# A change to a kernel

A Trainium2 kernel in Tile. Each change is traced through the code before it is run; then its result is given, and at the end why.

## The inputs

From the reference program:

~~~python
D_MODEL = 1024
BATCH = 1
SEQ = 1024
DEPTH = 2
N_A = DEPTH // 2
N_B = DEPTH - N_A
HEAD_DIM = 64
N_MIX_HEADS = 12
N_KV_GROUPS = 2
HEADS_PER_GROUP = N_MIX_HEADS // N_KV_GROUPS
N_MEM_HEADS = 4
N_MEM = 256
L_CMP = 32
CMP_STRIDE = 16
CMP_HIDDEN = 256
L_SEL = 64
TOP_N = 16
WINDOW = 512
Q_BLOCK = 128
D_FF = 2816
CONV_WIDTH = 3
ROPE_THETA = 10000.0
EPS = 1e-6
NEG = -1e30
FORCE_BONUS = 1e4
MIX_W = N_MIX_HEADS * HEAD_DIM
MEM_W = N_MEM_HEADS * HEAD_DIM
BRANCH_KV_W = 6 * N_KV_GROUPS * HEAD_DIM
GATE_W = 3 * N_MIX_HEADS
A_IN = MIX_W + BRANCH_KV_W + GATE_W + MEM_W
B_IN = MIX_W + MEM_W
SHARED_W = 2 * MIX_W + N_MIX_HEADS
kernel_name = "yoco_nsa_fox_hybrid"
_drawn_inputs = setup_inputs
def setup_inputs(seed: int = 0) -> dict:
    key = jax.random.key(seed)
    ks = jax.random.split(key, 24)
    f32 = jnp.float32
    nrm = lambda k, shape, scale: jax.random.normal(k, shape, f32) * scale
    return {
        "x": nrm(ks[0], (BATCH, SEQ, D_MODEL), 1.0),
        "mem": nrm(ks[1], (BATCH, N_MEM, D_MODEL), 1.0),
        "attn_norm": 1.0 + nrm(ks[2], (DEPTH, D_MODEL), 0.02),
        "ffn_norm": 1.0 + nrm(ks[3], (DEPTH, D_MODEL), 0.02),
        "mem_norm": 1.0 + nrm(ks[4], (DEPTH, D_MODEL), 0.02),
        "w_mem_kv": nrm(ks[5], (DEPTH, D_MODEL, 2 * MEM_W), D_MODEL ** -0.5),
        "w_o": nrm(ks[6], (DEPTH, MIX_W + MEM_W, D_MODEL), (MIX_W + MEM_W) ** -0.5),
        "w_up": nrm(ks[7], (DEPTH, D_MODEL, 2 * D_FF), D_MODEL ** -0.5),
        "conv_w": nrm(ks[8], (DEPTH, CONV_WIDTH, 2 * D_FF), CONV_WIDTH ** -0.5),
        "conv_b": nrm(ks[9], (DEPTH, 2 * D_FF), 0.01),
        "w_down": nrm(ks[10], (DEPTH, D_FF, D_MODEL), D_FF ** -0.5),
        "a_w_in": nrm(ks[11], (N_A, D_MODEL, A_IN), D_MODEL ** -0.5),
        "a_gate_b": nrm(ks[12], (N_A, GATE_W), 0.01),
        "a_cmp_pos": nrm(ks[13], (N_A, 2, L_CMP, HEAD_DIM), 0.1),
        "a_cmp_w1": nrm(ks[14], (N_A, 2, L_CMP * HEAD_DIM, CMP_HIDDEN), (L_CMP * HEAD_DIM) ** -0.5),
        "a_cmp_b1": nrm(ks[15], (N_A, 2, CMP_HIDDEN), 0.01),
        "a_cmp_w2": nrm(ks[16], (N_A, 2, CMP_HIDDEN, HEAD_DIM), CMP_HIDDEN ** -0.5),
        "a_cmp_b2": nrm(ks[17], (N_A, 2, HEAD_DIM), 0.01),
        "b_w_in": nrm(ks[18], (N_B, D_MODEL, B_IN), D_MODEL ** -0.5),
        "kv_norm": 1.0 + nrm(ks[19], (D_MODEL,), 0.02),
        "w_kv_shared": nrm(ks[20], (D_MODEL, SHARED_W), D_MODEL ** -0.5),
        "b_fgate": 3.0 + nrm(ks[21], (N_MIX_HEADS,), 0.1),
        "final_norm": 1.0 + nrm(ks[22], (D_MODEL,), 0.02),
    }
def setup_inputs(seed=0):
    import zlib
    import numpy as np
    out = dict(_drawn_inputs(seed))
    spreads = {}
    factors = {'attn_norm': 8.0,
     'ffn_norm': 2.77,
     'mem_norm': 8.0,
     'conv_b': 5.411,
     'a_gate_b': 8.0,
     'a_cmp_b1': 8.0,
     'a_cmp_b2': 8.0,
     'kv_norm': 8.0,
     'b_fgate': 7.574,
     'final_norm': 2.82}
    for name, (base, spread) in spreads.items():
        noise = np.random.default_rng([zlib.crc32(name.encode()), seed]).standard_normal(out[name].shape)
        drawn = base * np.exp(spread * noise) if base else spread * noise
        out[name] = __import__('jax').numpy.asarray(drawn.astype(out[name].dtype))
    for name, factor in factors.items():
        out[name] = (out[name] * factor).astype(out[name].dtype)
    return out
~~~

## The kernel

This version passes the check below. Parts that the changes do not touch are left out, as marked.

~~~python
import math
from contextlib import ExitStack
import concourse.bass as bass
import concourse.tile as tile
from concourse import mybir
from concourse._compat import with_exitstack
F32 = mybir.dt.float32
F32R = mybir.dt.float32r
BF16 = mybir.dt.bfloat16
AF = mybir.ActivationFunctionType
ALU = mybir.AluOpType
AX = mybir.AxisListType
PSUM = bass.MemoryType.PSUM
DRAM = bass.MemoryType.DRAM
P = 128
D = 1024
S = 1024
NT = S // P
KT = D // P
CH = 512
NH = 12
NG = 2
NMH = 4
HD = 64
NMEM = 256
DFF = 2816
NF = DFF // P
QSC = HD ** -0.5
EPS = 1e-6
NEG = -1e30
C_ID, C_RV, C_NH, C_CAU, C_WIN, C_CMP, C_TRI, C_ONE = 0, 128, 129, 130, 258, 386, 898, 1026
C_W = 1154
def f32(ap):
    return ap.bitcast(F32)
class Trunk:
    def __init__(self, ctx, tc, a, out):
        self.tc, self.nc, self.a, self.out = tc, tc.nc, a, out
        e = ctx.enter_context
        self.cp = e(tc.tile_pool(name="cp", bufs=1))
        self.wp = e(tc.tile_pool(name="wp", bufs=1))
        self.hp = e(tc.tile_pool(name="hp", bufs=1))
# ... lines 42 to 60 stand in the diff
        return self.sb(self.wp, shape, F32, "wr", 2)
    def whl(self, shape):
        return self.sb(self.wp, shape, F32R, "wh", 4), self.sb(self.wp, shape, F32R, "wl", 4)
    def hpair(self):
        return (self.sb(self.hp, [P, KT, CH], F32R, "hT", 4), self.sb(self.hp, [P, KT, CH], F32R, "hT", 4))
    def split(self, src, hi, lo, scale=None):
        nc = self.nc
        if scale is None:
            nc.scalar.activation(hi, src, AF.Copy)
            nc.vector.tensor_tensor(lo, src, f32(hi), ALU.subtract)
        else:
            nc.scalar.activation(hi, src, AF.Copy, scale=scale)
            nc.vector.scalar_tensor_tensor(lo, src, scale, f32(hi), ALU.mult, ALU.subtract)
    def constants(self):
        nc, cp, a = self.nc, self.cp, self.a
        c = cp.tile([P, C_CAU], F32, name="consts")
# ... lines 77 to 93 stand in the diff
        nc = self.nc
        ss = self.sb(pool, [P, 2], F32, "ss", 4)
        nc.scalar.activation(junk, x, AF.Square, accum_out=ss[:, 0:1])
        nc.vector.tensor_scalar(ss[:, 1:2], ss[:, 0:1], 1.0 / D, EPS, ALU.mult, ALU.add)
        r = self.sb(pool, [P, 1], F32, "rs", 4)
        nc.gpsimd.tensor_tensor(r, ss[:, 1:2], self.nhalf, ALU.pow)
        return r
    def norm_t(self, pool, x, gb, hi, lo, o):
        nc = self.nc
        xn = self.sb(pool, [P, D], F32, "xn", 2)
        r = self.rstd(pool, x, xn)
        if gb is None:
            nc.vector.tensor_scalar(xn, x, r, None, ALU.mult)
# ... lines 107 to 113 stand in the diff
            self.split(pt, hi[:, b * 4:(b + 1) * 4, o:o + P], lo[:, b * 4:(b + 1) * 4, o:o + P])
    def mm3(self, out, lt, rt, first, last):
        (lh, ll), (rh, rl) = lt, rt
        mm = self.nc.tensor.matmul
        mm(out, lh, rh, start=first, stop=False)
        mm(out, lh, rl, start=False, stop=False)
        mm(out, ll, rh, start=False, stop=last)
    def proj_t(self, wcol, h, chunks=2):
        a = self.psa()
        for c in range(chunks):
            for kt in range(KT):
                self.mm3(a[:, c * CH:(c + 1) * CH], wcol(kt), (h[c][0][:, kt, :], h[c][1][:, kt, :]), kt == 0, kt == KT - 1)
        return a
    def proj_c(self, ps, wcol, h, c):
        for kt in range(KT):
# ... lines 129 to 131 left out
    def load_cols(self, w, c0, width=P):
        raw = self.wraw([P, KT, width])
        self.nc.sync.dma_start(raw, w[:, c0:c0 + width].rearrange("(k p) n -> p k n", p=P))
        hi, lo = self.whl([P, KT, width])
        self.split(raw, hi, lo)
        return lambda kt: (hi[:, kt, :], lo[:, kt, :])
    def load_rows(self, w, k0, nk, cols, gcol=None):
        width = sum(n for _, n in cols)
        raw = self.wraw([P, nk, width])
        o = 0
        for c0, n in cols:
            self.nc.sync.dma_start(raw[:, :, o:o + n], w[k0 * P:(k0 + nk) * P, c0:c0 + n].rearrange("(k p) n -> p k n", p=P))
            o += n
        hi, lo = self.whl([P, nk, width])
        if gcol is None:
            self.split(raw, hi, lo)
        else:
            for k in range(nk):
                g = gcol[:, k0 + k:k0 + k + 1]
                self.nc.scalar.activation(hi[:, k, :], raw[:, k, :], AF.Identity, scale=g)
                self.nc.vector.scalar_tensor_tensor(lo[:, k, :], raw[:, k, :], g, f32(hi[:, k, :]), ALU.mult, ALU.subtract)
        return hi, lo
    def load_block(self, w, cols, gcol=None, step=2):
        tiles = [self.load_rows(w, k0, min(step, KT - k0), cols, gcol) for k0 in range(0, KT, step)]
        def at(kt, c0, n):
            hi, lo = tiles[kt // step]
            return hi[:, kt % step, c0:c0 + n], lo[:, kt % step, c0:c0 + n]
# ... lines 159 to 188 stand in the diff
        self.split(v, st[:, :, 0, :], st[:, :, 1, :])
        self.nc.sync.dma_start(dst, f32(st).rearrange("p h s d -> p h (s d)"))
    @staticmethod
    def groups(br):
        out, cur, off = [], [], 0
        for ii in sorted(br["spans"]):
            n = br["spans"][ii][1] - br["spans"][ii][0]
            if off % CH and off // CH != (off + n - 1) // CH:
                off = (off // CH + 1) * CH
            if off + n > 2 * CH:
                out.append(cur)
                cur, off = [], 0
            cur.append((ii, off, n))
            off += n
        return out + [cur]
    def score(self, it):
        nc, br, s = self.nc, it["br"], self.psa()
        it["s"] = s
        for ii, o, n in it["grp"]:
            k0, k1, masks = br["spans"][ii]
            b0 = o
            while b0 < o + n:
                b1 = min(o + n, (b0 // CH + 1) * CH)
                ms = [(mo, mk) for mo, mk in masks if b0 <= o + mo < b1]
# ... lines 213 to 230 left out
    def exponent(self, ap, it):
        nc, br, s = self.nc, it["br"], it["s"]
        tag, width, bufs = br["p"]
# ... lines 234 to 260 left out
    def turn_p(self, ap, st):
        nc, br, kb = self.nc, st["br"], st["br"]["kb"]
        tp = self.psb()
        for x, ii in enumerate(st["iis"]):
            o = st["j"] * kb - br["spans"][ii][0]
            nc.tensor.transpose(tp[0:kb, x * P:(x + 1) * P], br["pt"][ii][:, o:o + kb], self.ident)
        w = len(st["iis"]) * P
        t = self.sb(ap, [P, 2, CH], F32R, "pt", self.n_pt)
        st["src"], st["t"] = tp[0:kb, 0:w], t[0:kb, :, 0:w]
        nc.scalar.activation(st["t"][:, 0, :], st["src"], AF.Copy)
    def lower_p(self, st):
        self.nc.vector.tensor_tensor(st["t"][:, 1, :], st["src"], f32(st["t"][:, 0, :]), ALU.subtract)
    def value(self, st):
        u, iis = st["u"], st["iis"]
        if st["lo"]:
            u["o"] = self.psb()
        cols = slice(iis[0] * P, (iis[-1] + 1) * P)
# ... lines 278 to 284 stand in the diff
            u["start"] = len(steps)
            steps += self.value_steps(u)
        for k, u in enumerate(units):
            its = []
            for br in u["branches"]:
                gs = self.groups(br)
                its += [{"u": u, "br": br, "grp": g, "first": i == 0, "last": i == len(gs) - 1} for i, g in enumerate(gs)]
            its[0]["load"] = True
            lo = units[k - 1]["start"] - lead if k else -len(its) - lead
            span = u["start"] - lead - lo if k else len(its)
            for i, it in enumerate(its):
                it["at"] = max(lo + span * i // len(its), at.get(k - 1, -10 ** 9))
            at[k] = its[-1]["at"]
            items += its
        n_fill = units[-spare]["start"] if spare else len(steps)
        total, owed, done = sum(n for _, n, _ in work), 0.0, set()
        work = [[name, gen] for name, _, gen in work]
# ... lines 302 to 307 left out
        def advance():
            nonlocal total
            total -= 1
            if next(work[0][1], 0) == 0:
                done.add(work.pop(0)[0])
# ... lines 313 to 322 left out
        def finish(k, u):
# ... lines 324 to 328 left out
            after(k + 2, "exp", lambda: self.nc.scalar.activation(ot[:, 0, :], bt, AF.Copy))
            def out():
                self.nc.vector.tensor_tensor(ot[:, 1, :], bt, f32(ot[:, 0, :]), ALU.subtract)
                for i in range(2):
                    self.nc.sync.dma_start(u["dst"][c][i, h * HD:(h + 1) * HD, :], f32(ot[:, i, :]))
            after(k + 3, "max", out)
        first = min(it["at"] for it in items)
        for k in range(first, len(steps) + lag + 4):
# ... lines 337 to 339 left out
                self.turn_p(ap, st)
            run(k, "exp")
            if st:
                self.lower_p(st)
# ... lines 344 to 349 stand in the diff
                    owed -= 1
                    advance()
            if 0 <= k - lag < len(steps):
                self.value(steps[k - lag])
                if "hi" in steps[k - lag]:
                    finish(k, steps[k - lag]["u"])
        assert not work and not later
# ... lines 357 to 359 left out
    def mem_units(self, ap, qd, kv, od, tags, need, on):
        nc = self.nc
        kd, vd = kv
        for h in range(NMH):
            kv = {}
            for c in range(2):
                br = {"spans": {ii: (0, NMEM, []) for ii in range(4)}, "kb": P, "gate": None, "p": tags[c], "on": on}
                def load(h=h, c=c, br=br, kv=kv):
                    if c == 0:
                        kk = self.sb(ap, [P, NMEM], F32R, "mk", 1)
                        for i in range(2):
                            nc.sync.dma_start(f32(kk[i * HD:(i + 1) * HD, :]), kd[i, h * HD:(h + 1) * HD, :])
                        v = self.sb(ap, [P, 2, P], F32R, "mv", 1)
                        nc.sync.dma_start(f32(v), vd[:, h, :].rearrange("(t p) d -> p t d", p=P))
                        kv["k"], kv["v"] = kk, v
                    q = [self.sb(ap, [P, CH], F32R, f"qq{i}", self.n_q if i else 2) for i in range(2)]
                    for i in range(2):
                        for x in range(2):
                            p0 = (i ^ x) * HD
                            nc.sync.dma_start(f32(q[x][p0:p0 + HD, :]), qd[i, h * HD:(h + 1) * HD, c * CH:(c + 1) * CH])
                    v = kv["v"]
                    br.update(q=q, k=(kv["k"], kv["k"]), v=lambda j: v[:, j, :])
                yield {"branches": [br], "load": load, "needs": [need(h)], "at": (NH + h, c), "dst": od}
    def rope_cols(self, w, cols):
        x = [self.whl([P, KT, P]) for _ in range(2)]
        for b in range(2):
# ... lines 386 to 391 left out
            for s in range(2):
                hi = x[s][0][:, b * 4:(b + 1) * 4, :].rearrange("p k (h f) -> p k h f", h=4)
                lo = x[s][1][:, b * 4:(b + 1) * 4, :].rearrange("p k (h f) -> p k h f", h=4)
                self.split(rv[:, :, :, s, :], hi, lo)
        return [lambda kt, hi=hi, lo=lo: (hi[:, kt, :], lo[:, kt, :]) for hi, lo in x]
    def rope_proj(self, pool, h, w, cols, dst, r0, scale):
        nc = self.nc
        ws = self.rope_cols(w, cols)
        for c in range(2):
            s = slice(c * CH, (c + 1) * CH)
            cos = self.sb(pool, [P, CH], F32, "cos", 1)
# ... lines 403 to 415 stand in the diff
                nc.vector.tensor_tensor(t, x2, tb, ALU.mult)
                nc.gpsimd.tensor_tensor(r, r, t, op)
                st = self.sb(pool, [P, 2, CH], F32R, "st", 2)
                self.split(r, st[:, 0, :], st[:, 1, :], scale)
                for i in range(2):
# ... lines 421 to 440 stand in the diff
            ls = slice(hf * 8, (hf + 1) * 8)
            nc.vector.memset(u[:, :, :, 63:64], 0.0)
            for g in range(NG):
                gs = slice(g * HD, (g + 1) * HD)
                blk = ps[gs, :].rearrange("p (n l two) -> p l n two", two=2, l=8)
                for par in range(2):
# ... lines 447 to 452 stand in the diff
            for i in range(4):
                l = b * 4 + i
                self.mm3(h1, (uh[:, l, :], ul[:, l, :]), (hi[:, i, :], lo[:, i, :]), l == 0, l == 15)
        bb = self.sb(pool, [P, 256 + HD], F32, "cb", 1)
        nc.sync.dma_start(bb[:, 0:256], a["a_cmp_b1"][0, kind:kind + 1, :].to_broadcast([P, 256]))
        nc.sync.dma_start(bb[:, 256:], a["a_cmp_b2"][0, kind:kind + 1, :].to_broadcast([P, HD]))
# ... lines 459 to 464 stand in the diff
        th = self.sb(pool, [P, 2, 2, P], F32R, "cth", 1)
        self.split(tp, th[:, 0], th[:, 1])
        w2 = self.sb(pool, [P, 2, HD], F32, "cw2", 1)
# ... lines 468 to 482 stand in the diff
        self.qm0 = self.dp.tile([2, NMH * HD, S], F32, name="qm0")
        self.gates = self.cp.tile([P, NT, NH * 3], F32, name="gates")
# ... lines 485 to 503 stand in the diff
                    self.mm3(ps, (hh[:, kt, o:o + P], hl[:, kt, o:o + P]), wv(kt, 0, 292), kt == 0, kt == KT - 1)
# ... lines 505 to 540 stand in the diff
    def load_o(self, od):
        oT = []
        for c in range(2):
            pair = self.hpair()
            for kt in range(KT):
                for i in range(2):
# ... lines 547 to 564 stand in the diff
    def units0(self, ap, od):
        nc = self.nc
        t_s, t_w, t_c = [("ps0", 1280, 1), ("ps1", 3328, 1)], [("pw0", 1280, 1), ("pw1", 2560, 1)], ("pc", 256, 2)
        for g in range(NG):
            kk, vv = {}, {}
            vc = self.vc[:, g].rearrange("n s d -> n (s d)")
            for h in range(g * 6, g * 6 + 6):
                for c in range(2):
                    sp_c = {ii: (0, 64, [(0, self.m_cmp[:, (c * 4 + ii) * 64:(c * 4 + ii + 1) * 64])]) for ii in range(4)}
                    sp_w = {}
                    for ii in range(4):
                        i = c * 4 + ii
                        k0 = max(0, i - 4) * P
                        sp_w[ii] = (k0, (i + 1) * P, [(i * P - k0, self.m_cau)] + ([(0, self.m_win)] if i >= 4 else []))
                    brs = [{"spans": self.causal(c, self.m_cau), "kb": P, "p": t_s[c], "on": "pool"},
                           {"spans": sp_w, "kb": P, "p": t_w[c], "on": "pool"},
                           {"spans": sp_c, "kb": 64, "p": t_c, "on": "pool"}]
                    def load(g=g, h=h, c=c, kk=kk, vv=vv, vc=vc, brs=brs):
                        if not kk:
                            for b in range(2):
                                kk[b] = self.sb(ap, [P, S], F32R, "kk", 2)
                                for i in range(2):
                                    for half in range(2):
                                        p0, r0 = i * HD + half * 32, (b * NG + g) * 32
                                        nc.sync.dma_start(f32(kk[b][p0:p0 + 32, :]), self.kd0[i, half, r0:r0 + 32, :])
                                vt = self.sb(ap, [P, NT, P], F32R, "vv", 2)
                                nc.sync.dma_start(f32(vt), self.vd0[:, b * NG + g, :].rearrange("(t p) d -> p t d", p=P))
                                vv[b] = vt
                        q = [self.sb(ap, [P, CH], F32R, f"qq{i}", self.n_q if i else 2) for i in range(2)]
                        for i in range(2):
                            for half in range(2):
                                for x in range(2):
                                    p0 = (i ^ x) * HD + half * 32
                                    nc.sync.dma_start(f32(q[x][p0:p0 + 32, :]), self.qd0[i, half, h * 32:(h + 1) * 32, c * CH:(c + 1) * CH])
                        gt = self.sb(ap, [P, 3, 4], F32, "gt", 2)
                        nc.vector.tensor_copy(gt, self.gates[:, c * 4:(c + 1) * 4, h * 3:(h + 1) * 3].rearrange("p t b -> p b t"))
                        if c == 0:
                            nc.vector.tensor_tensor(gt[:, 0, 0:1], gt[:, 0, 0:1], self.rv, ALU.mult)
# ... lines 603 to 615 stand in the diff
                    self.mm3(ps, (oh[:, kt, o:o + P], ol[:, kt, o:o + P]), w(kt, 0, CH), kt == 0, kt == KT - 1)
                xs = self.x[:, t, n * CH:(n + 1) * CH]
                nc.vector.tensor_tensor(xs, ps, xs, ALU.add)
    def conv_cols(self, pool, l):
        nc, a = self.nc, self.a
        cw = pool.tile([P, 4, 2 * NF], F32, name=f"cw{l}")
        for b in range(2):
# ... lines 623 to 627 left out
            tp = self.psb()[:, 0:88]
            nc.tensor.transpose(tp, raw, self.ident[0:88, 0:88])
            nc.vector.tensor_copy(cw[:, b * 2:b * 2 + 2, :].rearrange("p j m -> p (j m)"), tp)
        return cw
    def ffn(self, l):
        nc, a, tc = self.nc, self.a, self.tc
        with tc.tile_pool(name=f"f{l}", bufs=1) as pool:
            cw = self.conv_cols(pool, l)
            gb = self.gain(pool, a["ffn_norm"][l:l + 1, :])
# ... lines 637 to 640 left out
            def pair(m):
                ws = [self.load_cols(w_up, m * P), self.load_cols(w_up, DFF + m * P)]
                ps = [self.psa() for _ in range(2)]
# ... lines 644 to 648 left out
                for s in range(2):
                    i = m + s * NF
                    u = self.sb(pool, [P, S], F32, "u", 3)
                    nc.scalar.activation(u, ps[s], AF.Identity, bias=cw[:, 3, i:i + 1], scale=cw[:, 2, i:i + 1])
                    nc.vector.scalar_tensor_tensor(u[:, 1:], ps[s][:, :S - 1], cw[:, 1, i:i + 1], u[:, 1:], ALU.mult, ALU.add)
                    nc.vector.scalar_tensor_tensor(u[:, 2:], ps[s][:, :S - 2], cw[:, 0, i:i + 1], u[:, 2:], ALU.mult, ALU.add)
                    us.append(u)
                nc.scalar.activation(us[0], us[0], AF.Silu)
                nc.vector.tensor_tensor(us[0], us[0], us[1], ALU.mult)
                gh = self.sb(pool, [P, S], F32R, "gh", 3)
                gl = self.sb(pool, [P, S], F32R, "gl", 3)
                self.split(us[0], gh, gl)
                return gh, gl
            def down(m0, gs):
                ws = []
                for m in range(m0, m0 + len(gs)):
                    hi, lo = self.load_rows(w_down, m, 1, [(0, D)])
# ... lines 666 to 672 stand in the diff
                        xs = self.x[:, t, n * CH:(n + 1) * CH]
                        nc.vector.tensor_tensor(xs, ps, xs, ALU.add)
            G = 2
            for m0 in range(0, NF, G):
                down(m0, [pair(m) for m in range(m0, m0 + G)])
    def layer1_norm(self):
        self.xd = self.dp.tile([S, D], F32, name="xd")
        h = [self.hpair() for _ in range(2)]
        with self.tc.tile_pool(name="l1n", bufs=1) as pool:
            for t in range(NT):
                self.nc.sync.dma_start(self.xd[t * P:(t + 1) * P, :], self.x[:, t, :])
                self.norm_t(pool, self.x[:, t, :], None, h[t // 4][0], h[t // 4][1], (t % 4) * P)
        return h
    def layer1_proj(self, h):
# ... lines 687 to 689 left out
        self.qd1 = self.dp.tile([2, (NH + NMH) * HD, S], F32, name="qd1")
        self.vd1 = self.dp.tile([S, NH, 2 * HD], F32, name="vd1")
        self.dd = self.dp.tile([4, NH, S], F32, name="dd")
        with tc.tile_pool(name="l1p", bufs=1) as pool:
            graw = pool.tile([16, P], F32, name="graw")
            nc.sync.dma_start(graw[0:8, :], a["kv_norm"].rearrange("(k p) -> k p", p=P))
            nc.sync.dma_start(graw[8:16, :], a["attn_norm"][1].rearrange("(k p) -> k p", p=P))
            tp = self.psb()[:, 0:16]
            nc.tensor.transpose(tp, graw, self.ident[0:16, 0:16])
            gc = self.cp.tile([P, 16], F32, name="gc")
            nc.vector.tensor_copy(gc, tp)
            fb = pool.tile([P, NH], F32, name="fb")
            nc.sync.dma_start(fb, a["b_fgate"].rearrange("(o n) -> o n", o=1).to_broadcast([P, NH]))
            z = pool.tile([P, NT, NH], F32, name="z")
# ... lines 704 to 710 stand in the diff
                        self.mm3(ps, (hh[:, kt, o:o + P], hl[:, kt, o:o + P]), w(kt, 0, 390), kt == 0, kt == KT - 1)
                    st = self.sb(pool, [P, 7, 2, HD], F32R, "sv1", 2)
                    if n == 0:
                        v = ps[:, 0:384].rearrange("p (h d) -> p h d", d=HD)
                        self.split(v, st[:, 0:6, 0, :], st[:, 0:6, 1, :])
                        self.split(ps[:, 384:390], st[:, 6, 0, 0:6], st[:, 6, 1, 0:6])
# ... lines 717 to 719 left out
                    else:
                        self.split(ps[:, 0:58], st[:, 0, 0, 6:64], st[:, 0, 1, 6:64])
                        v = ps[:, 58:378].rearrange("p (h d) -> p h d", d=HD)
                        self.split(v, st[:, 1:6, 0, :], st[:, 1:6, 1, :])
# ... lines 724 to 729 left out
    def forget(self, pool, z):
# ... lines 731 to 758 left out
        for b in range(2):
            tp = self.psb()[0:NH, :]
# ... lines 761 to 766 left out
        for i in range(4):
            nc.sync.dma_start(self.dd[i], f32(rows[i]))
    def layer1_attn(self, h, gc):
        od = self.o_dram(1)
        wkv, wq = self.a["w_kv_shared"], self.a["b_w_in"][0]
        self.n_pt, self.n_q = 3, 1
        with self.tc.tile_pool(name="l1a", bufs=1) as ap:
            def proj(w, g, dst, m, scale):
                at = self.load_block(w, [(m * P, P)], g, 8)
                yield from self.plain_proj(ap, h, lambda kt: at(kt, 0, P), dst, m, scale)
            def k(m):
                return ("k", m), 9, proj(wkv, gc[:, 0:8], self.kd1, m, None)
            def q(m):
                return ("q", m), 9, proj(wq, gc[:, 8:16], self.qd1, m, QSC)
            work = [k(0), q(0), q(6), k(1), q(1), k(2), q(2), q(7)]
# ... lines 782 to 788 stand in the diff
            self.attention(ap, units, work, 5)
        return self.load_o(od)
    def units1(self, ap, od):
        nc = self.nc
        t_s = [("ps0", 1280, 2), ("ps1", 3328, 2)]
        qx = [ap.tile([P, CH], F32R, name=f"qx{i}") for i in range(2)]
        ky = [ap.tile([P, S], F32R, name=f"ky{i}") for i in range(2)]
        one = self.dp.tile([2, S], F32, name="one")
        for r in range(2):
            for j in range(8):
                nc.sync.dma_start(one[r:r + 1, j * P:(j + 1) * P], self.a["consts"][0:1, C_ONE:])
# ... lines 800 to 804 left out
        for h in range(NH):
            kv = {}
            for c in range(2):
                br = {"spans": self.causal(c, self.m_cau), "kb": P, "gate": None, "p": t_s[c], "on": "dve"}
                def load(h=h, c=c, kv=kv, br=br):
                    hs, cs = slice(h * HD, (h + 1) * HD), slice(c * CH, (c + 1) * CH)
                    kx, x = ky[h % 2], qx[c]
                    if c == 0:
                        kk = self.sb(ap, [P, S], F32R, "kk", 2)
# ... lines 814 to 828 left out
    def final(self):
        nc, a, tc = self.nc, self.a, self.tc
        with tc.tile_pool(name="fin", bufs=1) as pool:
            gb = self.gain(pool, a["final_norm"].rearrange("(o n) -> o n", o=1))
            for t in range(NT):
                xn = self.sb(pool, [P, D], F32, "xn", 3)
                r = self.rstd(pool, self.x[:, t, :], xn)
                nc.vector.scalar_tensor_tensor(xn, self.x[:, t, :], r, gb, ALU.mult, ALU.mult)
                nc.sync.dma_start(self.out[0, t * P:(t + 1) * P, :], xn)
    def dump(self):
        for t in range(NT):
            self.nc.sync.dma_start(self.out[0, t * P:(t + 1) * P, :], self.x[:, t, :])
    def residual(self, pool, src):
        self.x = pool.tile([P, NT, D], F32, name="x")
        for t in range(NT):
            self.nc.sync.dma_start(self.x[:, t, :], src[t * P:(t + 1) * P, :])
# ... lines 845 to 851 stand in the diff
            if stop == "o0":
                return self.dump()
            self.ffn(0)
            if stop == "f0":
                return self.dump()
            h = self.layer1_norm()
        oT = self.layer1_attn(*self.layer1_proj(h))
        with tc.tile_pool(name="x1", bufs=1) as xp:
            self.residual(xp, self.xd)
            self.out_proj(1, oT)
# ... lines 862 to 868 left out
def shape_constants():
# ... lines 870 to 891 left out
    return {"consts": c, "rope": np.ascontiguousarray(np.tile(rope, (1, 4, 1))), "rope_cmp": np.concatenate([rc, rc], 0)}
# ... lines 893 to 911 left out
~~~

## The check

Each version is built for the chip and then run in the instruction-level simulator with its race detector on. The run must end, and the outputs must be finite and agree with the reference within bounds. A version can fail by a data race, a semaphore race, a deadlock, NaN or inf, wrong values, a read of memory that it has not written, or a refusal by the build. The simulator fills memory that was never written with NaN and refuses most reads of bytes that still belong to an earlier tile. Tile gives a tile its slot at its first write; tiles of one tag take their slots in the order in which the code first writes them, while other ready work may be reordered; a deadlock over slots is found when the kernel is built. The race detector takes semaphore waits and drains, with what follows from them, as order. Queue order serves between TensorE's matmuls and transposes, except in the row-tile case below; on another engine it does not order a compute instruction's write after an earlier compute instruction's read, whatever the distance. It also counts as data races, when nothing orders them, two engines on one PSUM bank and 32-partition quadrant, reads included; two matmuls from different row tiles of one tiling mode into one bank and quadrant; and two Pool instructions in which different Q7 cores both read or both write the same 16 partitions, the cores being counted from each operand's start partition. A wait on an engine's compute instruction covers its earlier compute instructions. Most reads of SBUF or PSUM bytes last written under another tensor's name are refused, padding included.

## Change 1, to the kernel above

~~~diff
--- before.py
+++ after.py
@@ -42,19 +42,13 @@
         self.pp = e(tc.tile_pool(name="pp", bufs=1, space=PSUM))
         self.dp = e(tc.tile_pool(name="dp", bufs=1, space=DRAM))
         self.uid = 0
-        self.turn = 0
     def nm(self, s):
         self.uid += 1
         return f"{s}_{self.uid}"
     def psa(self):
         return self.pp.tile([P, 2 * CH], F32, tag="psa", name=self.nm("psa"), bufs=2)
     def psb(self):
-        return self.pp.tile([P, CH], F32, tag="psb", name=self.nm("psb"), bufs=3)
-    def psp(self):
-        return self.pp.tile([P, CH], F32, tag="psp", name=self.nm("psp"), bufs=1)
-    def psd(self):
-        self.turn = (self.turn + 1) % 4
-        return self.psp() if self.turn == 3 else self.psb()
+        return self.pp.tile([P, CH], F32, tag="psb", name=self.nm("psb"), bufs=4)
     def sb(self, pool, shape, dtype, tag, bufs):
         return pool.tile(shape, dtype, tag=tag, name=self.nm(tag), bufs=bufs)
     def wraw(self, shape):
@@ -77,17 +71,17 @@
         nc.sync.dma_start(c, a["consts"][:, 0:C_CAU])
         self.ident = c[:, C_ID:C_ID + P]
         self.rv = c[:, C_RV:C_RV + 1]
-        cb = cp.tile([P, C_TRI - C_CAU], BF16, name="constb")
         self.identb = cp.tile([P, P], BF16, name="identb")
         nc.vector.tensor_copy(self.identb, self.ident)
-        with self.tc.tile_pool(name="cm", bufs=1) as pool:
-            m = pool.tile([P, C_TRI - C_CAU], F32, name="masks")
-            nc.sync.dma_start(m, a["consts"][:, C_CAU:C_TRI])
-            nc.vector.tensor_copy(cb, m)
+        self.cb = cp.tile([P, C_TRI - C_CAU], BF16, name="constb")
+        self.nhalf = c[:, C_NH:C_NH + 1]
+    def masks(self, pool):
+        m, cb = pool.tile([P, C_TRI - C_CAU], F32, name="masks"), self.cb
+        self.nc.sync.dma_start(m, self.a["consts"][:, C_CAU:C_TRI])
+        self.nc.vector.tensor_copy(cb, m)
         self.m_cau, self.m_win, self.m_cmp = cb[:, 0:P], cb[:, P:2 * P], cb[:, 2 * P:]
-        self.nhalf = c[:, C_NH:C_NH + 1]
-    def gain(self, pool, row):
-        g = self.sb(pool, [P, D], F32, "gb", 1)
+    def gain(self, pool, row, bufs=1):
+        g = self.sb(pool, [P, D], F32, "gb", bufs)
         self.nc.sync.dma_start(g, row.to_broadcast([P, D]))
         return g
     def rstd(self, pool, x, junk):
@@ -107,7 +101,7 @@
         else:
             nc.vector.scalar_tensor_tensor(xn, x, r, gb, ALU.mult, ALU.mult)
         for b in range(2):
-            pt = self.psd().rearrange("p (k t) -> p k t", k=4)
+            pt = self.psb().rearrange("p (k t) -> p k t", k=4)
             for k in range(4):
                 kt = b * 4 + k
                 nc.tensor.transpose(pt[:, k, :], xn[:, kt * P:(kt + 1) * P], self.ident)
@@ -159,30 +153,33 @@
         return at
     def mem_kv(self, pool, l):
         nc, a = self.nc, self.a
-        gb = self.gain(pool, a["mem_norm"][l:l + 1, :])
-        mh = self.sb(pool, [P, KT, NMEM], F32R, "m8", 2)
-        ml = self.sb(pool, [P, KT, NMEM], F32R, "m8", 2)
+        gb = self.gain(pool, a["mem_norm"][l:l + 1, :], 2)
+        mh = self.sb(pool, [P, KT, NMEM], F32R, "m8", 4)
+        ml = self.sb(pool, [P, KT, NMEM], F32R, "m8", 4)
         for t in range(NMEM // P):
             xl = self.sb(pool, [P, D], F32, "xl", 2)
             nc.sync.dma_start(xl, a["mem"][0, t * P:(t + 1) * P, :])
             self.norm_t(pool, xl, gb, mh, ml, t * P)
+            yield
         w = self.load_block(a["w_mem_kv"][l], [(0, 512)])
         kd = self.dp.tile([2, NMH * HD, NMEM], F32, name=f"kmem{l}")
         vd = self.dp.tile([NMEM, NMH, 2 * HD], F32, name=f"vmem{l}")
+        self.mem.append((kd, vd))
         for m in range(2):
-            ps = self.psd()[:, 0:NMEM]
+            ps = self.psb()[:, 0:NMEM]
             for kt in range(KT):
                 self.mm3(ps, w(kt, m * P, P), (mh[:, kt, :], ml[:, kt, :]), kt == 0, kt == KT - 1)
             st = self.sb(pool, [P, 2, NMEM], F32R, "st", 2)
             self.split(ps, st[:, 0, :], st[:, 1, :])
             for i in range(2):
                 nc.sync.dma_start(kd[i, m * P:(m + 1) * P, :], f32(st[:, i, :]))
+            yield
         for t in range(NMEM // P):
-            ps = self.psd()[:, 0:NMEM]
+            ps = self.psb()[:, 0:NMEM]
             for kt in range(KT):
                 self.mm3(ps, (mh[:, kt, t * P:(t + 1) * P], ml[:, kt, t * P:(t + 1) * P]), w(kt, 256, 256), kt == 0, kt == KT - 1)
             self.store_v(pool, ps, vd[t * P:(t + 1) * P], NMH)
-        return kd, vd
+            yield
     def store_v(self, pool, ps, dst, nh):
         st = self.sb(pool, [P, nh, 2, HD], F32R, "sv", 2)
         v = ps.rearrange("p (h d) -> p h d", d=HD)
@@ -278,7 +275,7 @@
         for i in range(2):
             self.nc.tensor.matmul(u["o"][:, cols], st["br"]["v"](st["j"]), st["t"][:, i, :],
                                   start=st["lo"] and i == 0, stop="hi" in st and i == 1)
-    def attention(self, ap, units, work, spare, lead=3, lag=2):
+    def attention(self, ap, units, work, spare, lead=3, lag=2, lead_work=2):
         units = list(units)
         steps, items, at = [], [], {}
         for k, u in enumerate(units):
@@ -344,6 +341,10 @@
             run(k, "norm")
             while items and items[0]["at"] <= k:
                 begin(k, items.pop(0))
+            if k < 0 and lead_work and items:
+                for _ in range(lead_work):
+                    if work:
+                        advance()
             if st and k < n_fill:
                 owed += max(total, 0) / (n_fill - k)
                 while owed >= 1 and work:
@@ -403,13 +404,13 @@
             sin = self.sb(pool, [P, CH], F32, "sin", 1)
             for i, tb in enumerate((cos, sin)):
                 nc.sync.dma_start(tb, self.a["rope"][i, :, s])
-            x1 = self.psp()
+            x1 = self.psb()
             yield from self.proj_c(x1, ws[0], h, c)
             r1 = self.sb(pool, [P, CH], F32, "rt0", 1)
             r2 = self.sb(pool, [P, CH], F32, "rt1", 1)
             nc.vector.tensor_tensor(r1, x1, cos, ALU.mult)
             nc.vector.tensor_tensor(r2, x1, sin, ALU.mult)
-            x2 = self.psp()
+            x2 = self.psb()
             yield from self.proj_c(x2, ws[1], h, c)
             for half, (r, tb, op) in enumerate(((r1, sin, ALU.subtract), (r2, cos, ALU.add))):
                 t = self.sb(pool, [P, CH], F32, "rt2", 1)
@@ -421,20 +422,22 @@
                     nc.sync.dma_start(dst[i, half, r0:r0 + P, s], f32(st[:, i, :]))
     def plain_proj(self, pool, h, wcol, dst, m, scale=None):
         for c in range(2):
-            ps = self.psp()
+            ps = self.psb()
             yield from self.proj_c(ps, wcol, h, c)
             st = self.sb(pool, [P, 2, CH], F32R, "st", 2)
             self.split(ps, st[:, 0, :], st[:, 1, :], scale)
             for i in range(2):
                 self.nc.sync.dma_start(dst[i, m * P:(m + 1) * P, c * CH:(c + 1) * CH], f32(st[:, i, :]))
-    def compress(self, pool, kind, ps, k):
+    def compress(self, pool, h, w, kind, ct):
         nc, a = self.nc, self.a
+        ps = self.proj_t(self.load_cols(w, 768 + kind * P), h)
+        yield
         pos = self.sb(pool, [P, 32], F32, "cpos", 1)
         with nc.allow_non_contiguous_dma(reason="small"):
             for g in range(NG):
                 nc.sync.dma_start(pos[g * HD:(g + 1) * HD, :], a["a_cmp_pos"][0, kind].rearrange("l d -> d l"))
-        uh = self.sb(pool, [P, 16, NG * 64], F32R, "m8", 2)
-        ul = self.sb(pool, [P, 16, NG * 64], F32R, "m8", 2)
+        uh = self.sb(pool, [P, 16, NG * 64], F32R, "m8", 4)
+        ul = self.sb(pool, [P, 16, NG * 64], F32R, "m8", 4)
         posv = pos.rearrange("p (l two) -> p l two", two=2)
         for hf in range(2):
             u = self.sb(pool, [P, 8, NG, 64], F32, "cu", 1)
@@ -447,6 +450,7 @@
                     nc.vector.tensor_tensor(u[par * HD:(par + 1) * HD, :, g, 0:63], blk[:, :, hf:hf + 63, par],
                                             posv[gs, ls, par:par + 1].to_broadcast([HD, 8, 63]), ALU.add)
             self.split(u.rearrange("p l g n -> p l (g n)"), uh[:, ls, :], ul[:, ls, :])
+        yield
         h1 = self.psb()[:, 0:256]
         for b in range(4):
             hi, lo = self.load_rows(a["a_cmp_w1"][0, kind], b * 4, 4, [(0, 256)])
@@ -459,6 +463,7 @@
         h1s = self.sb(pool, [P, 256], F32, "ch", 1)
         nc.vector.tensor_tensor(h1s, h1, bb[:, 0:256], ALU.add)
         nc.scalar.activation(h1s, h1s, AF.Gelu_apprx_tanh)
+        yield
         tp = self.psb()[:, 0:256].rearrange("p (k n) -> p k n", k=2)
         for k2 in range(2):
             nc.tensor.transpose(tp[:, k2, :], h1s[:, k2 * P:(k2 + 1) * P], self.ident)
@@ -468,15 +473,41 @@
         nc.sync.dma_start(w2, a["a_cmp_w2"][0, kind].rearrange("(k p) n -> p k n", p=P))
         w2s = self.sb(pool, [P, 2, 2, HD], F32R, "cw2s", 1)
         self.split(w2, w2s[:, 0], w2s[:, 1])
+        yield
         o = self.psb()[:, 0:HD]
         for k2 in range(2):
             self.mm3(o, (th[:, 0, k2, :], th[:, 1, k2, :]), (w2s[:, 0, k2, :], w2s[:, 1, k2, :]), k2 == 0, k2 == 1)
         res = self.sb(pool, [P, HD], F32, "cres", 2)
         nc.vector.tensor_tensor(res, o, bb[:, 256:], ALU.add)
-        return res
-    def layer0_proj(self):
+        yield
+        if kind == 0:
+            dup = pool.tile([P, 2, HD], F32, name="cdup")
+            t = pool.tile([P, 4, 32], F32, name="crt")
+            k1, k2 = res[:, 0:32], res[:, 32:64]
+            nc.vector.tensor_tensor(t[:, 0], k1, ct[:, 0], ALU.mult)
+            nc.vector.tensor_tensor(t[:, 1], k2, ct[:, 1], ALU.mult)
+            nc.vector.tensor_tensor(t[:, 2], k2, ct[:, 0], ALU.mult)
+            nc.vector.tensor_tensor(t[:, 3], k1, ct[:, 1], ALU.mult)
+            for d in range(2):
+                nc.vector.tensor_tensor(dup[:, d, 0:32], t[:, 0], t[:, 1], ALU.subtract)
+                nc.vector.tensor_tensor(dup[:, d, 32:64], t[:, 2], t[:, 3], ALU.add)
+            yield
+            tp = self.psb()[:, 0:P]
+            nc.tensor.transpose(tp, dup.rearrange("p d f -> p (d f)"), self.ident)
+            kv = tp.rearrange("p (g n) -> p g n", g=NG)
+            kh = pool.tile([P, NG, 64], F32R, name="kh")
+            nc.scalar.activation(kh, kv, AF.Copy)
+            nc.vector.tensor_copy(self.kc[0:HD], f32(kh[0:HD]))
+            nc.vector.tensor_tensor(self.kc[HD:], kv[HD:], f32(kh[HD:]), ALU.subtract)
+        else:
+            for g in range(NG):
+                vf = pool.tile([64, HD], F32, tag="vf", name=f"vf{g}", bufs=2)
+                nc.vector.tensor_copy(vf, res[g * 64:(g + 1) * 64, :])
+                self.split(vf, self.vc[:, g, 0, :], self.vc[:, g, 1, :])
+    def layer0_proj(self, cpool):
         nc, a, tc = self.nc, self.a, self.tc
         w = a["a_w_in"][0]
+        self.mem = []
         self.qd0 = self.dp.tile([2, 2, NH * 32, S], F32, name="qd0")
         self.kd0 = self.dp.tile([2, 2, 4 * 32, S], F32, name="kd0")
         self.vd0 = self.dp.tile([S, 4, 2 * HD], F32, name="vd0")
@@ -485,19 +516,24 @@
         self.kc = self.cp.tile([P, NG, 64], F32R, name="kc")
         self.vc = self.cp.tile([64, NG, 2, HD], F32R, name="vc")
         with tc.tile_pool(name="l0p", bufs=1) as pool:
-            gb = self.gain(pool, a["attn_norm"][0:1, :])
             h = [self.hpair() for _ in range(2)]
-            for t in range(NT):
-                xl = self.sb(pool, [P, D], F32, "xl", 2)
-                nc.sync.dma_start(xl, a["x"][0, t * P:(t + 1) * P, :])
-                self.norm_t(pool, xl, gb, h[t // 4][0], h[t // 4][1], (t % 4) * P)
+            xs = []
+            def load_x(t):
+                xs.append(self.sb(pool, [P, D], F32, "xl", 2))
+                nc.sync.dma_start(xs[t], a["x"][0, t * P:(t + 1) * P, :])
+            def norm(t):
+                self.norm_t(pool, xs[t], gb, h[t // 4][0], h[t // 4][1], (t % 4) * P)
+            load_x(0)
+            gb = self.gain(pool, a["attn_norm"][0:1, :], 2)
+            wv = self.load_block(w, [(1152, 128), (1408, 164)])
             gbias = pool.tile([P, NH * 3], F32, name="gbias")
             nc.sync.dma_start(gbias, a["a_gate_b"].to_broadcast([P, NH * 3]))
-            ct = pool.tile([P, 2, 32], F32, name="ct")
-            nc.sync.dma_start(ct, a["rope_cmp"])
-            wv = self.load_block(w, [(1152, 128), (1408, 164)])
+            norm(0)
             for t in range(NT):
-                ps = self.psd()[:, 0:292]
+                if t + 1 < NT:
+                    load_x(t + 1)
+                    norm(t + 1)
+                ps = self.psb()[:, 0:292]
                 hh, hl = h[t // 4]
                 o = (t % 4) * P
                 for kt in range(KT):
@@ -505,36 +541,20 @@
                 self.store_v(pool, ps[:, 0:256], self.vd0[t * P:(t + 1) * P], 4)
                 nc.vector.tensor_tensor(self.gates[:, t, :], ps[:, 256:292], gbias, ALU.add)
             nc.scalar.activation(self.gates, self.gates, AF.Sigmoid)
-            for _ in self.rope_proj(pool, h, w, [(1024, 128), (1280, 128)], self.kd0, 0, None):
-                pass
-            self.mem0 = self.mem_kv(pool, 0)
-            for kind in range(2):
-                ps = self.proj_t(self.load_cols(w, 768 + kind * P), h)
-                res = self.compress(pool, kind, ps, kind)
-                if kind == 0:
-                    dup = pool.tile([P, 2, HD], F32, name="cdup")
-                    t = pool.tile([P, 4, 32], F32, name="crt")
-                    k1, k2 = res[:, 0:32], res[:, 32:64]
-                    nc.vector.tensor_tensor(t[:, 0], k1, ct[:, 0], ALU.mult)
-                    nc.vector.tensor_tensor(t[:, 1], k2, ct[:, 1], ALU.mult)
-                    nc.vector.tensor_tensor(t[:, 2], k2, ct[:, 0], ALU.mult)
-                    nc.vector.tensor_tensor(t[:, 3], k1, ct[:, 1], ALU.mult)
-                    for d in range(2):
-                        nc.vector.tensor_tensor(dup[:, d, 0:32], t[:, 0], t[:, 1], ALU.subtract)
-                        nc.vector.tensor_tensor(dup[:, d, 32:64], t[:, 2], t[:, 3], ALU.add)
-                    tp = self.psb()[:, 0:P]
-                    nc.tensor.transpose(tp, dup.rearrange("p d f -> p (d f)"), self.ident)
-                    kv = tp.rearrange("p (g n) -> p g n", g=NG)
-                    kh = pool.tile([P, NG, 64], F32R, name="kh")
-                    nc.scalar.activation(kh, kv, AF.Copy)
-                    nc.vector.tensor_copy(self.kc[0:HD], f32(kh[0:HD]))
-                    nc.vector.tensor_tensor(self.kc[HD:], kv[HD:], f32(kh[HD:]), ALU.subtract)
-                else:
-                    for g in range(NG):
-                        vf = pool.tile([64, HD], F32, tag="vf", name=f"vf{g}", bufs=2)
-                        nc.vector.tensor_copy(vf, res[g * 64:(g + 1) * 64, :])
-                        self.split(vf, self.vc[:, g, 0, :], self.vc[:, g, 1, :])
-            self.mem1 = self.mem_kv(pool, 1)
+            self.masks(pool)
+            ct = pool.tile([P, 2, 32], F32, name="ct")
+            nc.sync.dma_start(ct, a["rope_cmp"])
+            comp = [self.compress(pool, h, w, kind, ct) for kind in range(2)]
+            mems = [self.mem_kv(pool, l) for l in range(2)]
+            keys = self.rope_proj(cpool, h, w, [(1024, 128), (1280, 128)], self.kd0, 0, None)
+            first = self.rope_proj(cpool, h, w, [(0, 256)], self.qd0, 0, QSC)
+            order = "kk c kkkk m kkkk d m kkkkkkk cc mm d c qq m dd n mm qq n c qq n d qq n cc qq n d qq nn cc qq dd qqqqqqq"
+            gens = {"k": keys, "q": first, "c": comp[0], "d": comp[1], "m": mems[0], "n": mems[1]}
+            for name in order.replace(" ", ""):
+                next(gens[name], None)
+            for g in (comp[0], comp[1], mems[0], mems[1], first):
+                for _ in g:
+                    pass
         return h
     def o_dram(self, l):
         return [self.dp.tile([2, NH * HD + NMH * HD, CH], F32, name=f"o{l}_{c}") for c in range(2)]
@@ -547,18 +567,21 @@
                     self.nc.sync.dma_start(f32(pair[i][:, kt, :]), od[c][i, kt * P:(kt + 1) * P, :])
             oT.append(pair)
         return oT
-    def layer0_attn(self, h):
+    def layer0(self):
+        with self.tc.tile_pool(name="l0c", bufs=1) as cpool:
+            return self.layer0_attn(cpool, self.layer0_proj(cpool))
+    def layer0_attn(self, cpool, h):
         od = self.o_dram(0)
         w = self.a["a_w_in"][0]
         self.n_pt, self.n_q = 3, 2
         with self.tc.tile_pool(name="l0a", bufs=1) as ap:
             def mem_q(m):
-                yield from self.plain_proj(ap, h, self.load_cols(w, 1572 + m * P), self.qm0, m, QSC)
-            work = [(("q", b), 17, self.rope_proj(ap, h, w, [(b * 256, 256)], self.qd0, b * P, QSC)) for b in range(3)]
+                yield from self.plain_proj(cpool, h, self.load_cols(w, 1572 + m * P), self.qm0, m, QSC)
+            work = [(("q", b), 17, self.rope_proj(cpool, h, w, [(b * 256, 256)], self.qd0, b * P, QSC)) for b in (1, 2)]
             work += [(("m", m), 9, mem_q(m)) for m in range(2)]
-            work = [work[i] for i in (0, 1, 3, 2, 4)]
+            work = [work[i] for i in (0, 2, 1, 3)]
             nsa = list(self.units0(ap, od))
-            mem = list(self.mem_units(ap, self.qm0, self.mem0, od, [("pw0", 1280, 1)] * 2, lambda h: ("m", h // 2), "pool"))
+            mem = list(self.mem_units(ap, self.qm0, self.mem[0], od, [("pw0", 1280, 1)] * 2, lambda h: ("m", h // 2), "pool"))
             units = nsa[:12] + mem[0:2] + nsa[12:16] + mem[2:4] + nsa[16:20] + mem[4:6] + nsa[20:22] + mem[6:8] + nsa[22:]
             self.attention(ap, units, work, 6)
         return self.load_o(od)
@@ -603,13 +626,13 @@
                         for b in range(2):
                             brs[b].update(q=q, k=(kk[b], kk[b]), v=lambda j, v=vv[b]: v[:, j, :], gate=gt[:, 1 + b, :])
                         brs[2].update(q=q, k=(self.kc[:, g, :], self.kc[:, g, :]), v=lambda j: vc, gate=gt[:, 0, :])
-                    yield {"branches": brs, "load": load, "needs": [("q", h // 4)], "at": (h, c), "dst": od}
+                    yield {"branches": brs, "load": load, "needs": [("q", h // 4)] if h >= 4 else [], "at": (h, c), "dst": od}
     def out_proj(self, l, oT):
         nc, a = self.nc, self.a
         for n in range(2):
             w = self.load_block(a["w_o"][l], [(n * CH, CH)])
             for t in range(NT):
-                ps = self.psd()
+                ps = self.psb()
                 oh, ol = oT[t // 4]
                 o = (t % 4) * P
                 for kt in range(KT):
@@ -666,7 +689,7 @@
                     ws.append((hi[:, 0, :], lo[:, 0, :]))
                 for t in range(NT):
                     for n in range(2):
-                        ps = self.psd()
+                        ps = self.psb()
                         for k, ((gh, gl), (wh, wl)) in enumerate(zip(gs, ws)):
                             self.mm3(ps, (gh[:, t * P:(t + 1) * P], gl[:, t * P:(t + 1) * P]),
                                      (wh[:, n * CH:(n + 1) * CH], wl[:, n * CH:(n + 1) * CH]), k == 0, k == len(gs) - 1)
@@ -704,7 +727,7 @@
             for n in range(2):
                 w = self.load_block(wkv, [(768 + n * 390, 390)], gc[:, 0:8])
                 for t in range(NT):
-                    ps = self.psd()[:, 0:390]
+                    ps = self.psb()[:, 0:390]
                     hh, hl = h[t // 4]
                     o = (t % 4) * P
                     for kt in range(KT):
@@ -782,7 +805,7 @@
             for m in range(3, 6):
                 work += [k(m), q(m)]
             fox = list(self.units1(ap, od))
-            mem = list(self.mem_units(ap, self.qd1[:, NH * HD:, :], self.mem1, od, [("ps0", 1280, 2)] * 2, lambda h: ("q", 6 + h // 2), "dve"))
+            mem = list(self.mem_units(ap, self.qd1[:, NH * HD:, :], self.mem[1], od, [("ps0", 1280, 2)] * 2, lambda h: ("q", 6 + h // 2), "dve"))
             units = []
             for i in range(6):
                 units += fox[4 * i:4 * i + 4] + (mem[2 * i:2 * i + 2] if i < 4 else [])
@@ -845,7 +868,7 @@
     def run(self, stop=None):
         a, tc = self.a, self.tc
         self.constants()
-        oT = self.layer0_attn(self.layer0_proj())
+        oT = self.layer0()
         with tc.tile_pool(name="x0", bufs=1) as xp:
             self.residual(xp, a["x"][0])
             self.out_proj(0, oT)
~~~

### Trace

1. Diff, in order.
 - `psp`, `psd` go and `psb` gets `bufs=4`; every former user of those two now takes `psb`.
 - `constants` keeps `constb`; a new `masks(pool)` fills it. `gain` takes `bufs`.
 - `mem_kv` becomes a generator: `m8` 4 slots, `gb` 2, result appended to `self.mem`.
 - `attention` gets `lead_work=2`, advancing work at k < 0.
 - `rope_proj`, `plain_proj` use `psb`.
 - `compress` becomes a generator that holds the projection, the rope of the compressed key and the `kc`/`vc` writes.
 - `layer0_proj(cpool)` prefetches `xl`, then steps six generators by the string `order`.
 - `layer0` wraps both phases in pool `l0c`; the first query block leaves `work`, and `needs` is empty for h < 4.
 - `mem0`/`mem1` become `self.mem[0]`/`[1]`; `run` calls `layer0`.

2. PSUM banks. `psa` is [128, 1024] fp32, 4 KiB, so 2 banks × 2 slots = 4. `psb` is one bank × 4 = 4. The total is 8, and the Trainium skill's PSUM page gives 8 banks per partition. It fits.

3. SBUF in the new `l0p` phase, in bytes per partition.
 - `cp`: 544 + 256 + 1536 + 1152 + 512 + 1024 + 64 = 5088.
 - `wp`: 2×4096 + 4×4096 + 4×4096 = 40960, taking the partly unprinted `wr` use at 4096.
 - `hp`: 4 × 16384 = 65536.
 - `l0c`: cos, sin, rt0, rt1, rt2 at 2048 each, plus `st` 2×4096 = 18432.
 - `l0p`: xl, xn, gb 24576; m8 32768; st and sv 8192; ss, rs 256; gbias, ct 416; masks 3072; cpos 128; cu 4096; cb 1280; ch 1024; cth 2048; cw2 512; cw2s 1024; cres, cdup, crt, kh, vf 2560; sum 81952.
 - Total 211968 against about 208 KiB (the SBUF page's usable figure). About 1 KiB remains, so no refusal follows here.

4. Are `m_cau`, `m_win`, `m_cmp` set before use? `self.masks(pool)` runs in `layer0_proj`, and `units0` reads them afterwards in `layer0_attn`. `constb` is written whole by `tensor_copy(cb, m)`. Closed.

5. Is `self.mem[0]` layer 0? `self.mem.append((kd, vd))` executes on each generator's third `next`. `m` reaches its third call in "cc mm"; `n` reaches its third later, in "c qq n". The order is right.

6. Do `keys` and `first` collide on the one-slot tags cos, sin, rt0, rt1? Work counts say 17 calls exhaust a `rope_proj` (four `proj_c` runs with 4 yields each, plus the last call). The k's are 2 + 4 + 4 + 7 = 17 and all precede the first q. Closed.

7. Which generators hold `wh`/`wl` slots across a yield? `whl` gives `"wh", 4` and `"wl", 4`.
 - `rope_proj`: `x = [self.whl([P, KT, P]) for _ in range(2)]`, 2 slots until its last `proj_c`.
 - `compress`: 1 slot in `load_cols`, then four tiles in turn at h1, each used before the yield.
 - `mem_kv`: `load_block(..., [(0, 512)])` with `step=2` makes KT/2 = 4 tiles, all four slots, read by every product through the sixth call.

8. `m` by hand. Calls 1 and 2 are the two norms. Call 3 loads the four tiles and does m = 0; call 4 does m = 1; calls 5 and 6 do the values, `w(kt, 256, 256)` for kt 0..7, so all four tiles are read there. The string: "m" (1), "m" (2), "mm" (3, 4), then "d c qq", then "m" (5), then "dd n", then "mm" (6, 7).

9. At "qq" the first `next` of `first` runs `ws = self.rope_cols(w, cols)`, which writes two new `wh` and two new `wl` tiles. The four slots of each tag hold `m`'s weights: `keys` ended before, and the h1 blocks of `c` ran in "cc" before "mm". No slot frees until `m`'s call 6, which the code writes after these. Is that only a delay, since other ready work may be moved ahead?

10. `m`'s call 5 needs `ps = self.psb()[:, 0:NMEM]`. In the code `first` takes `x1 = self.psb()` in its first call, ahead of it. Tiles of one tag are first written in code order, so call 5's `ps` cannot be written until x1 has been. The first write of x1 is a matmul on `ws[0]`, which is split into the `wh` tile that has no slot. The cycle: x1 needs `wh`; `wh` needs the last reads of `m`'s weights; those reads write `psb` tiles that come after x1. Four free PSUM banks do not help, since the order and not the count blocks. No other `wh` tile can be released.

11. A second place: `n`'s third call, in "c qq n", loads four `wh` tiles when q has made 6 of 17 calls and holds two. Six are wanted of four. Here `n`'s first product on kt = 0 can start, so its `psb` is first written, but it stays open for kt 4..7. The `psb` tiles of n's calls 3 to 6 then come to fill the four banks ahead of q's last x2, which q needs before releasing its weights. This blocks too, independently of step 10.

12. Remaining places. With `needs` empty for h < 4, q block 0 is drained within `order`, whose 21 q's exceed the 17 calls, so `qd0` rows 0..127 of each half precede their loads. In `attention`, the held `psb` tiles are the projection, up to two outputs and one `tp`, four in all; the finishing lines are left out in part, so nothing more rests on this. `nc.vector.tensor_tensor(self.kc[HD:], kv[HD:], f32(kh[HD:]), ...)` has one PSUM input, legal by the PSUM page.

13. Ranking. The slot cycle of steps 9 and 10 stands on every schedule that keeps first writes of a tag in order, and it is met when the kernel is built, before any run. Step 11 would be met only later. The forecast is a deadlock over the `wh`/`wl` slots; the doubt left is the scheduler's freedom over `psb` order.

Verdict before the run: it deadlocks (chance of passing: 10 in 100).

### Result

The version deadlocked.

~~~text
DeadlockException: Deadlock detected!
Tile cb_200_1232 (needed by I-1233, InstDMACopy from kernel.py::461) is waiting for a slot of tag 'cb' of pool 'l0p' (bufs=1); all of that tag's slots are held by cb_149_973.
Tile cw2s_205_1246 (needed by I-1247, InstActivation from kernel.py::63) is waiting for a slot of tag 'cw2s' of pool 'l0p' (bufs=1); all of that tag's slots are held by cw2s_175_1094.
Tile sin_252_1506 (needed by I-1508, InstDMACopy from kernel.py::406) is waiting for a slot of tag 'sin' of pool 'l0c' (bufs=1); all of that tag's slots are held by sin_183_1114.
Tile cos_251_1505 (needed by I-1507, InstDMACopy from kernel.py::406) is waiting for a slot of tag 'cos' of pool 'l0c' (bufs=1); all of that tag's slots are held by cos_182_1113.
Tile wh_176_1097 (needed by I-1103, InstActivation from kernel.py::63) is waiting for a slot of tag 'wh' of pool 'wp' (bufs=4); all of that tag's slots are held by wh_152_981, wh_155_987, wh_158_993, wh_161_999.
Tile wr_188_1160 (needed by I-1161, InstDMACopy from kernel.py::137) is waiting for a slot of tag 'wr' of pool 'wp' (bufs=2); all of that tag's slots are held by wr_180_1101, wr_181_1107.
If the tiles on a line above must be live at the same time, raise bufs= for their tag or give some of them another tag.
  line 931, in kernel: with tile.TileContext(nc) as tc:
~~~

## Trying a fix

Steps 9 and 10 found the `wh` half: wh_176 is the first query block's, and wh_152, 155, 158, 161 are `m`'s four tiles. The `cb` line shows a second cycle. cb_149 is written in `c`'s call 3 and read until call 5; `order` places `d`'s calls 3 and 4 ("dd") earlier. cb_200 waits for call 5, whose `o = self.psb()` follows `d`'s `tp`, which needs `h1s`, hence cb_200. cw2s_205 waits for call 5 too, but `d`'s `tp` does not need it. A repair must let `m` and `n` each finish their products with no other `wh` demand; putting `d`'s call 3 after `c`'s call 5 removes the `cb` cycle. About 1 KiB of SBUF is left, so more 4 KiB slots do not fit; the string alone can supply both, step 11 included.

~~~diff
--- before.py
+++ after.py
@@ -549,5 +549,5 @@
             keys = self.rope_proj(cpool, h, w, [(1024, 128), (1280, 128)], self.kd0, 0, None)
             first = self.rope_proj(cpool, h, w, [(0, 256)], self.qd0, 0, QSC)
-            order = "kk c kkkk m kkkk d m kkkkkkk cc mm d c qq m dd n mm qq n c qq n d qq n cc qq n d qq nn cc qq dd qqqqqqq"
+            order = "kk c kkkk m kkkk d m kkkkkkk cc mm d c mm c nn c nn c nnn qq dd qqqq d qqqq d qqqqqqq"
             gens = {"k": keys, "q": first, "c": comp[0], "d": comp[1], "m": mems[0], "n": mems[1]}
             for name in order.replace(" ", ""):
~~~

`m`'s four weight tiles now end at its call 6, `n`'s likewise before the first q, and q's two leave two for `d`'s blocks. `m8` peaks at four, `psa` at two, and cb, cth and cw2s pass from `c` to `d` after `c`'s call 5. Each tag then has a slot in code order. The remaining risk is the attention phase, where `lead_work` and the shared `psb` rest partly on left-out lines, and the tight SBUF total. Chance of passing: 83 in 100.

The patched version passed the check.

The patched version passed, so `order` alone cures the deadlock, the build's refusal; it was not run on a chip. The two halves of the new order were not tested apart. "A repair must let `m` and `n` each finish their products with no other `wh` demand" is too strong: what must be kept out is a `wh` demand that finds no free slot and whose `psb` tile comes ahead of one that those products still have to write. The patch gives up interleaving the first query block with `m` and `n`, keeping it with `d`.

## Why change 1 failed

The deciding rule is the check's: tiles of one tag are first written in code order, and a slot is free only after the last use of its tile. A held tile whose last reader writes or reads a later `psb` tile therefore cannot be waited for by the first write of an earlier one. Before the change `mem_kv` ran whole, the key projection was drained by its own loop, and `compress` finished one kind before the next, so no two of them held slots across each other's calls.

On a chip. The build stops while the instructions are being ordered, so no program exists and nothing reaches a chip.

The trace in hindsight. The forecast was right, and by the reported cause. Steps 9 and 10 decided it, and the result settles step 13's doubt about freedom over `psb` order. Step 12 left the one-slot tags `cb` and `cw2s` untraced, which the message also lists. It also missed a further place of the `wh` cycle: `d`'s call 3, in "dd", wants `wh` tiles for its `h1` while `m` holds all four, and `h1` comes ahead of the `psb` tile of `m`'s call 6. Step 11's fault was not run alone; the patched version lacks it, since `n` makes all its products before the first q. The pass bears out steps 2 and 3: PSUM and SBUF fit. Step 6's 17 rests on the work count, `proj_c` being partly left out.

To carry over. When generators that share slot-limited tags are interleaved by a fixed string, list at each yield which slots stay held, one-slot tags included, and check that their last readers need no tile placed later in any tag's order than a first write that waits for those slots.
